# A change to a kernel

A Trainium2 kernel in raw Bass. Each change is traced through the code before it is run; then its result is given, and at the end why.

## The inputs

From the reference program:

~~~python
D_MODEL = 1024
BATCH = 1
SEQ = 256
DEPTH = 2
GRID_W = 64
CTX_LEN = 256
N_MIXERS = 2
N_HYENA = (DEPTH + N_MIXERS - 1) // N_MIXERS
N_MLSTM = DEPTH // N_MIXERS
N_SUB = 3
N_MOD = 3 * N_SUB
D_FF = 2816
NORM_EPS = 1e-6
POS_BASE = 10000.0
HY_ORDER = 2
HY_SHORT = 3
HY_EMB = 33
HY_BANDS = (HY_EMB - 1) // 2
HY_FILT_HIDDEN = 64
HY_DECAY_SLOW = -math.log(1e-2) / 1.5
HY_DECAY_FAST = -math.log(1e-2) / 0.3
ML_INNER = 2 * D_MODEL
ML_HEADS = 4
ML_HEAD_DIM = ML_INNER // ML_HEADS
ML_QKV_BLOCK = 4
ML_CONV = 3
ML_CHUNK = 64
ML_NORM_EPS = 1e-5
ML_FGATE_BIAS_LO = 3.0
ML_FGATE_BIAS_HI = 6.0
kernel_name = 'hyena_mlstm_macaron_dit'
~~~

## The kernel

This version passes the check below. Parts that the changes do not touch are left out, as marked.

~~~python
import math
from contextlib import ExitStack
import numpy as np
import concourse.bass as bass
from concourse import mybir
F32 = mybir.dt.float32
F32R = mybir.dt.float32r
ALU = mybir.AluOpType
ACT = mybir.ActivationFunctionType
P = 128
D = 1024
KT = D // P
CTX = 256
LAT = 256
TOK = CTX + LAT
FF = 2816
FT = FF // P
NFI = FF // 256
NFO = FT // 2
NORM_EPS = 1e-6
BLK = 2048
# ... lines 22 to 26 left out
FILT = 64
EMB = 33
# ... lines 29 to 34 stand in the diff
G_HYIN, G_HYOUT, G_MLUP, G_MLDN = 33, 45, 115, 131
N_BLOCKS = 172
# ... lines 37 to 46 left out
def build(nc, dram):
    at, n_vec = column_places()
    with ExitStack() as ctx:
# ... lines 50 to 55 left out
        def over(name, shape, offset, dt=F32):
            return nc.alloc_sbuf_tensor_at(name, shape, dt, offset=offset)
        def sem(name):
            return ctx.enter_context(nc.semaphore(name))
# ... lines 60 to 67 left out
        ada_at = place[0]
        ada_raw = fixed("ada_raw", [P, 2, 4, 512])
        scr_at = place[0]
        scratch = fixed("scratch", [P, 24, TOK])
        tmp_at = place[0]
        place[0] += 8192
        kst_at = place[0]
# ... lines 75 to 80 stand in the diff
        ones = fixed("ones", [P, P])
        cols4 = fixed("cols4", [P, 2, 4])
        cond_pad = fixed("cond_pad", [P, KT, 32])
# ... lines 84 to 86 left out
        def col(name, i=0, n=1):
            return vec[:, at[name] + i:at[name] + i + n]
# ... lines 89 to 94 stand in the diff
        diag = over("diag", [P, 4, P], nrm + 12288)
        sq_sum = over("sq_sum", [P, TOK], nrm + 14336)
        w3aug = over("w3aug", [P, 4096], scr_at)
# ... lines 98 to 143 left out
        ps = ctx.enter_context(nc.psum_tensor("ps", [P, 8, 512], F32))
        s_const, s_tok, s_pos = sem("const_loaded"), sem("tokens_loaded"), sem("pos_loaded")
        s_mlp, s_w3, s_decay, s_fdft = sem("mlp_loaded"), sem("w3_loaded"), sem("decay_loaded"), sem("filter_dft_loaded")
        s_dft, s_bdt, s_mask, s_out = sem("dft_loaded"), sem("gate_w_loaded"), sem("mask_loaded"), sem("out_stored")
        w_loaded = [sem("w_loaded0"), sem("w_loaded1")]
        w_hi_done, w_lo_done, w_used = sem("w_hi_done"), sem("w_lo_done"), sem("w_used")
# ... lines 150 to 155 stand in the diff
        sq_added, in_free = sem("sq_added"), sem("in_free")
        coef_ready, silu_done, mul_done = sem("coef_ready"), sem("silu_done"), sem("mul_done")
        in_hi, in_lo, y_done = sem("in_hi"), sem("in_lo"), sem("y_done")
        f_pe, f_act, f_dve = sem("filter_pe"), sem("filter_act"), sem("filter_dve")
        pad_zero, pad_ready, conv_step = sem("pad_zero"), sem("pad_ready"), sem("conv_step")
        t_done, t_evac, fwd_done, fwd_evac = sem("t_done"), sem("t_evac"), sem("fwd_done"), sem("fwd_evac")
        pw_done, inv_done, z_done, hy_step = sem("pw_done"), sem("inv_done"), sem("z_done"), sem("hy_step")
        comb_step = sem("comb_step")
        masked = sem("masked")
        bd_loaded = [sem("bd_loaded0"), sem("bd_loaded1")]
        xm_ready, xc_step, xc_ready, xs_done = sem("xm_ready"), sem("xc_step"), sem("xc_ready"), sem("xs_done")
        kq_done, kq_evac, v_done, v_evac, qkv_done = (
            sem("kq_done"), sem("kq_evac"), sem("v_done"), sem("v_evac"), sem("qkv_done"))
        sc_done, sc_evac, z_evac = sem("sc_done"), sem("sc_evac"), sem("z_evac")
        sel_done, row_act, row_dve = sem("sel_done"), sem("row_act"), sem("row_dve")
# ... lines 171 to 201 left out
        def _(sp):
# ... lines 203 to 221 left out
            sp.wait_ge(f_pe, PE_F["im1"])
            sp.dma_start(pos[:], dram["pos"]).then_inc(s_pos, 16)
            sp.wait_ge(f_pe, PE_F["sums1"])
            load_w(0)
            sp.wait_ge(f_pe, PE_F["im2"])
# ... lines 227 to 229 left out
            sp.wait_ge(w_used, G_HYOUT)
            sp.dma_start(dft_h[:], dram["dft_f"]).then_inc(s_dft, 16)
            sp.dma_start(dft_i[:], dram["dft_i"]).then_inc(s_dft, 16)
            load_w(47)
            load_w(48)
            sp.wait_ge(pw_done, 8)
            for kind in range(3):
# ... lines 237 to 243 stand in the diff
                load_w(g)
            sp.wait_ge(qkv_done, 4)
            sp.dma_start(bd[:, 0], dram["bd"][2]).then_inc(bd_loaded[0], 16)
            for g in range(121, 124):
                load_w(g)
            sp.wait_ge(qkv_done, 8)
            sp.dma_start(bd[:, 1], dram["bd"][3]).then_inc(bd_loaded[1], 16)
            load_pairs(124, 4)
            load_w(132)
            sp.wait_ge(w_used, G_MLDN)
            sp.dma_start(mask[:], dram["mask"]).then_inc(s_mask, 16)
            load_pairs(133, 19)
            load_w(171)
            for k in (0, KT // 2):
                sp.wait_ge(out_ready, k + KT // 2)
                sp.dma_start(dram["out"][:, k:k + KT // 2], out_sb[:, k:k + KT // 2]).then_inc(s_out, 16)
            sp.wait_ge(s_out, 32)
        @block.gpsimd
# ... lines 262 to 273 stand in the diff
                hd, jt = it // 2, it % 2
                pool.wait_ge(sc_evac, hd + 1)
                pool.tensor_tensor(score_b[:, hd, jt], score[:, hd, jt, LATC], mask[:, 1, jt], ALU.mult).then_inc(masked, 1)
                pool.wait_ge(masked, 2 * it + 1)
                pool.tensor_tensor(score[:, hd, jt, LATC], score[:, hd, jt, LATC], mask[:, 0, jt],
                                   ALU.mult).then_inc(masked, 1)
        @block.scalar
        def _(act):
            def split_w(g, i=0):
# ... lines 283 to 285 left out
                if g >= 2:
                    act.wait_ge(w_used, g - 1 + 2 * i)
                act.activation(w_hi[:, g % 2, :], w_raw[:, g % 2, :], ACT.Copy).then_inc(w_hi_done, 1)
            def squares(n, cols, tiles=range(KT)):
                if n > 0:
                    act.activation(col("warm"), col("one"), ACT.Sqrt)
                for m in tiles:
                    act.wait_ge(h_ready, 8 * n + m + 1)
# ... lines 294 to 298 left out
            def root(n, cols):
                w = (cols.stop - cols.start) // P
# ... lines 301 to 307 stand in the diff
                        if c.start >= cols.start:
                            last = act.activation(act_hi[:, k, c], tn[:, k % 4, c], ACT.Identity,
                                                  bias=mods[:, 24 * n + k, cd:cd + 1])
                    last.then_inc(uhi_ready, 1)
            def ffn_in(f, cols, first_out):
                g0 = G_FFN[f]
                def step(p, i=0):
                    if p > 0 or f > 0:
                        act.wait_ge(mul_done, NFI * f + p + i)
                    act.wait_ge(w_used, g0 + 2 * p + 1 + 2 * i)
                    act.activation(silu_g[:, :, cols], ps[:, 0:2, cols], ACT.Silu).then_inc(silu_done, 1)
                    split_w(g0 + 2 * p + 2, i)
                    if p == NFI - 1:
                        first_out()
                    split_w(g0 + 2 * p + 3, i)
                step(0)
                with act.Fori(0, NFI - 2) as i:
                    step(1, i)
                step(NFI - 1)
            def out_proj(o, cols, src, first_ready):
                g0, nb = OUT_BLOCKS[o], OUT_N[o]
                def split_in(b, i=0):
                    if b < 2:
                        first_ready(act, b)
                    else:
                        act.wait_ge(w_used, g0 + b - 1 + 2 * i)
                        if o == 1:
                            act.wait_ge(z_done, 8)
                        if o == 4:
                            act.wait_ge(ym_ready, b // 2 + 1)
                    s = 2 * (b % 2)
                    act.activation(act_hi[:, s:s + 2, cols], src(b, i), ACT.Copy).then_inc(in_hi, 1)
                def step(b, i=0):
                    split_w(g0 + b + 2, i)
                    if b + 2 < nb:
                        split_in(b + 2, i)
                def first():
                    split_in(0)
                    split_in(1)
                def rest():
                    loops = 0 if o == 4 else (nb - 3) // 2
                    if loops:
                        with act.Fori(0, loops) as i:
                            step(0, i)
                            step(1, i)
                    for b in range(2 * loops, nb - 1):
                        step(b)
                return first, rest
# ... lines 356 to 396 left out
            act.activation(rnorm[:], rnorm[:], ACT.Sqrt, bias=col("eps_filt")).then_inc(f_act, 1)
            def hidden_tiles(cols):
                return lambda b, i: hidden[:, bass.ds(2 * b + 4 * i, 2), cols]
            def ffn(f, n, cols):
                first, rest = out_proj(n, cols, hidden_tiles(cols), lambda e, b: e.wait_ge(in_free, 2 * f + b + 1))
                ffn_in(f, cols, first)
                rest()
                squares(n + 1, cols)
# ... lines 405 to 410 stand in the diff
            def hy_in(j, i=0):
                for t in range(2):
# ... lines 413 to 415 left out
                    if t == 0:
                        act.wait_ge(w_used, G_HYIN + j + 1 + 2 * i)
                    if j > 0:
                        act.wait_ge(conv_step, 3 * (tile - 1) + 12 * i)
                    act.activation(pad[:, t, :, 1:257],
                                   ps[:, 2 * (j % 2) + t, :].rearrange("p (s n) -> p s n", s=2), ACT.Identity,
                                   bias=vec[:, bass.ds(at["hy_b_in"] + tile + 4 * i, 1)]).then_inc(pad_ready, 1)
# ... lines 423 to 437 left out
            first, rest = out_proj(1, ALLC, lambda b, i: hyp[:, 2 * b:2 * b + 2, :],
# ... lines 439 to 549 left out
            first, rest = out_proj(4, LATC, lambda b, i: ym[:, bass.ds(2 * b + 4 * i, 2), :],
# ... lines 551 to 559 left out
        def _(dve):
# ... lines 561 to 566 left out
            def ada_copy(q):
                dve.wait_ge(ada_used, 2 * q + 2)
                if not isinstance(q, int) or q > 0:
                    dve.wait_ge(ada_cols, q)
                dve.tensor_copy(ada_part[:], ps[:, 4, :]).then_inc(ada_evac, 1)
            def ada_bias(q):
                dve.wait_ge(ada_cols, q + 1)
# ... lines 574 to 587 stand in the diff
                dve.wait_ge(std_ready, n + 1)
                dve.reciprocal(cols4[:, 1, 0:w], cols4[:, 0, 0:w]).then_inc(rstd_ready, 1)
                dve.wait_ge(rstd_ready, n + 1)
# ... lines 591 to 598 stand in the diff
                def lo(k):
                    dve.wait_ge(uhi_ready, 8 * n + k + 1)
                    for c, cd in SEQS:
                        if c.start >= cols.start:
                            last = dve.scalar_tensor_tensor(act_lo[:, k, c], tn[:, k % 4, c],
                                                            mods[:, 24 * n + k, cd:cd + 1],
                                                            act_hi[:, k, c].bitcast(F32), ALU.add, ALU.subtract)
                    last.then_inc(u_ready, 1)
                for k in range(KT):
                    if final:
                        dve.scalar_tensor_tensor(out_sb[:, k, :], h[:, k, cols], col("final_g", k), ps[:, 6, cols],
                                                 ALU.mult, ALU.mult).then_inc(out_ready, 1)
                        continue
                    if k >= 4:
                        dve.wait_ge(u_ready, k - 3 + 8 * n)
                    for c, cd in SEQS:
                        if c.start >= cols.start:
                            last = dve.scalar_tensor_tensor(tn[:, k % 4, c], h[:, k, c], coef_a[:, n, k, cd:cd + 1],
                                                            ps[:, 6, c], ALU.mult, ALU.mult)
                    last.then_inc(tn_ready, 1)
                    if k > 0:
# ... lines 620 to 657 stand in the diff
                    dve.wait_ge(in_hi, IN_BEFORE[o] + b + 1 + 2 * i)
                    s = 2 * (b % 2)
                    dve.tensor_tensor(act_lo[:, s:s + 2, cols], src(b, i), act_hi[:, s:s + 2, cols].bitcast(F32),
                                      ALU.subtract).then_inc(in_lo, 1)
                if o == 1:
                    src = lambda b, i: hyp[:, 2 * b:2 * b + 2, :]
                elif o == 4:
                    src = lambda b, i: ym[:, bass.ds(2 * b + 4 * i, 2), :]
                else:
                    src = lambda b, i: hidden[:, bass.ds(2 * b + 4 * i, 2), cols]
                def step(b, i=0):
                    split_w(g0 + b + 2, i)
                    if b + 2 < nb:
                        split_in(b + 2, src, i)
# ... lines 672 to 678 stand in the diff
                    if loops:
                        with dve.Fori(0, loops) as i:
                            step(0, i)
                            step(1, i)
                    for b in range(2 * loops, nb - 2):
                        step(b)
                    dve.wait_ge(coef_ready, 2 * o + 2)
                    for m in range(KT):
                        dve.wait_ge(y_done, 8 * o + m + 1)
                        for c, cd in SEQS:
                            if c.start >= cols.start:
                                last = dve.scalar_tensor_tensor(h[:, m, c], ps[:, m, c], coef_g[:, o, m, cd:cd + 1],
                                                                h[:, m, c], ALU.mult, ALU.add)
                        last.then_inc(h_ready, 1)
                        if m >= 2:
# ... lines 694 to 703 stand in the diff
            two_pi = 2 * math.pi
# ... lines 705 to 710 left out
            for stage in range(2):
# ... lines 712 to 714 left out
                dve.tensor_scalar(X, ps[0:FILT, 2, 0:256], bias, col("f_freq", stage)[0:FILT],
                                  ALU.add, ALU.mult).then_inc(f_dve, 1)
                dve.wait_ge(f_dve, n + 1)
                dve.tensor_scalar(N, X, 1.0 / two_pi, magic, ALU.mult, ALU.add).then_inc(f_dve, 1)
# ... lines 719 to 725 left out
                dve.scalar_tensor_tensor(X, N, -c3, X, ALU.mult, ALU.add).then_inc(f_dve, 1)
                dve.wait_ge(f_dve, n + 6)
                dve.tensor_scalar(X, X, pi32, -pi32, ALU.min, ALU.max).then_inc(f_dve, 1)
            for u in range(4):
# ... lines 730 to 739 left out
                if u > 0:
# ... lines 741 to 757 stand in the diff
                    for m in range(KT):
                        dve.tensor_tensor(h[:, m, LATC], h[:, m, LATC], pos[:, m, :], ALU.add).then_inc(h_ready, 1)
                if u == 2:
# ... lines 761 to 777 stand in the diff
                def c(first):
                    return vec[:, bass.ds(first + tile + per * i, 1)]
                n = 3 * tile + 3 * per * i
                dve.tensor_scalar(dst, pad[:, t, :, 1:257], c(w0 + wn), c(b0), ALU.mult, ALU.add).then_inc(step_sem, 1)
                dve.wait_ge(step_sem, n + 1)
                dve.scalar_tensor_tensor(dst, pad[:, t, :, 0:256], c(w0), dst, ALU.mult, ALU.add).then_inc(step_sem, 1)
                dve.wait_ge(step_sem, n + 2)
                dve.scalar_tensor_tensor(dst, pad[:, t, :, 2:258], c(w0 + 2 * wn), dst,
                                         ALU.mult, ALU.add).then_inc(step_sem, 1)
# ... lines 787 to 794 left out
            def own(ins):
                steps[0] += 1
                ins.then_inc(hy_step, 1)
# ... lines 798 to 802 left out
            for m in range(KT):
                for c, cd in SEQS:
                    ins = dve.tensor_scalar(h[:, m, c], h[:, m, c], gb[:, m, cd:cd + 1], None, ALU.add)
            own(ins)
            hy_in(1)
            with dve.Fori(0, 5) as i:
# ... lines 809 to 816 stand in the diff
                zr, zi, kr, ki = z[:, 0:2], z[:, 2:4], k[:, 0:2], k[:, 2:4]
# ... lines 818 to 830 left out
                dve.tensor_tensor(zi, zi, pwb[:], ALU.add).then_inc(pw_done, 1)
            def gate(st):
# ... lines 833 to 838 left out
                for ct in range(4):
                    ins = dve.tensor_scalar(gate_t[:, ct], v[:, ct], col("hy_skip", 8 * o + 4 * c + ct), None, ALU.mult)
# ... lines 841 to 843 left out
                for ct in range(4):
                    ins = dve.scalar_tensor_tensor(gate_t[:, ct], ps[:, inv_bank(st) + ct // 2, ct % 2 * 256:ct % 2 * 256 + 256],
# ... lines 846 to 849 left out
                dve.tensor_tensor(v, gate_t[:], x, ALU.mult).then_inc(z_done, 1)
# ... lines 851 to 855 left out
            first, rest = out_proj(1, ALLC)
# ... lines 857 to 866 stand in the diff
                w = w4[:, kind].rearrange("p t (j a) -> p t j a", a=1).to_broadcast([P, IT, 4, 16])
                ins = dve.tensor_tensor(wg4[:, kind], wg4[:, kind], w, ALU.mult)
            ins.then_inc(comb_step, 1)
            dve.wait_ge(comb_step, 1)
            for kind in range(3):
                ins = dve.tensor_tensor(wg4[:, kind, :, 0:2], wg4[:, kind, :, 0:2], wg4[:, kind, :, 2:4], ALU.add)
            ins.then_inc(comb_step, 1)
            dve.wait_ge(comb_step, 2)
            for kind in range(3):
                ins = dve.tensor_tensor(wg4[:, kind, :, 0], wg4[:, kind, :, 0], wg4[:, kind, :, 1], ALU.add)
            ins.then_inc(comb_step, 1)
# ... lines 878 to 884 stand in the diff
            for j in range(8):
# ... lines 886 to 894 left out
                for t in range(2):
                    tile = 2 * j + t
                    dve.wait_ge(xc_ready, tile + 1)
                    dve.tensor_scalar(xs[:, tile, :], xc[:, t, LATC], col("ml_skip", tile), None,
                                      ALU.mult).then_inc(xs_done, 1)
# ... lines 900 to 956 left out
            def gate_heads(g, halves):
                dve.wait_ge(z_evac, 8)
                for half in halves:
                    c0 = 8 * g + 4 * half
# ... lines 961 to 966 left out
            for it in range(8):
# ... lines 968 to 975 left out
                dve.scalar_tensor_tensor(p[:, 0, :], p[:, 0, :], 1.0, score[:, hd, jt, :], ALU.min, ALU.mult,
                                         accum_out=qn[:, 0:1]).then_inc(a_dve, 1)
                dve.wait_ge(a_exp, 2 * it + 2)
                dve.scalar_tensor_tensor(p[:, 1, 0:CTX], p[:, 1, 0:CTX], 1.0, score[:, hd, jt, 0:CTX], ALU.min, ALU.mult,
                                         accum_out=qn[:, 1:2]).then_inc(a_dve, 1)
                dve.scalar_tensor_tensor(p[:, 1, LATC], p[:, 1, LATC], 1.0, score_b[:, hd, jt], ALU.min, ALU.mult,
                                         accum_out=qn_b).then_inc(a_dve, 1)
# ... lines 983 to 1006 left out
            first, rest = out_proj(4, LATC)
# ... lines 1008 to 1013 left out
            ffn(3, 5, LATC)
            norm(6, LATC, final=True)
        @block.tensor
# ... lines 1017 to 1024 stand in the diff
                pe.matmul(out, wh, xl, start=False, stop=False)
                return pe.matmul(out, wl, xh, start=False, stop=stop)
            def in_block(g, i, bank, cols, norm_n=None, frees=False):
# ... lines 1028 to 1031 left out
                for k in range(KT):
# ... lines 1033 to 1046 left out
                    for t in range(2):
                        c = slice(t * P, t * P + P)
                        mm = product(ps[:, bank + t, cols], (wh[:, k, c], wl[:, k, c]),
                                     (act_hi[:, k, cols], act_lo[:, k, cols]), k == 0, k == KT - 1)
# ... lines 1051 to 1065 stand in the diff
                ada_half(q, 1)
            def ada_turn(q):
                pe.wait_ge(ada_evac, q + 1)
                if not isinstance(q, int) or q > 0:
                    pe.wait_ge(ada_mods, q)
                for t in range(4):
# ... lines 1072 to 1130 stand in the diff
                    wl = w_lo[:, sw, :].rearrange("p (k c) -> p k c", c=D)
                    return lambda k, m: ((wh[:, k, m * P:m * P + P], wl[:, k, m * P:m * P + P]),
                                         (act_hi[:, 2 * s + k, cols], act_lo[:, 2 * s + k, cols]))
                def step(b, i=0):
                    pe.wait_ge(w_lo_done, g0 + b + 1 + 2 * i)
                    pe.wait_ge(in_lo, IN_BEFORE[o] + b + 1 + 2 * i)
                    ops = operands(b)
                    order = range(KT)
                    if b == 0:
                        order = {1: (2, 3, 4, 5, 6, 7, 0, 1), 4: (6, 7, 0, 1, 2, 3, 4, 5)}.get(
                            o, (4, 5, 6, 7, 0, 1, 2, 3))
                    turns = [(k, m) for k in range(2) for m in order] if o != 4 or b else \
                        [(k, m) for m in order for k in range(2)]
                    for k, m in turns:
                        if b == 0 and k == 0:
                            if o == 1 and m == 0:
                                pe.wait_ge(z_done, 8)
                            elif o == 4 and m == 6:
                                pe.wait_ge(pv_evac, 8)
                            elif o == 4 and 2 <= m <= 5:
                                if m == 2:
                                    between()
                                pe.wait_ge(ym_step, 2 * m + 6)
                            elif f is not None and m == 0:
                                pe.wait_ge(mul_done, NFI * (f + 1))
                        w, x = ops(k, m)
                        mm = product(ps[:, m, cols], w, x, b == 0 and k == 0, False)
                    mm.then_inc(w_used, 1)
# ... lines 1159 to 1170 left out
                for m in range(KT):
                    for k in range(2):
# ... lines 1173 to 1179 stand in the diff
            pe.matmul(ps[0:FILT, 2, 0:256], fsmall[0:EMB, 0:FILT], fsmall[0:EMB, FILT:FILT + 256],
                      start=True, stop=True).then_inc(f_pe, 1)
            keep_warm(7, 3)
# ... lines 1183 to 1211 left out
            keep_warm(7, 6)
            taps(0)
            keep_warm(7, 2)
# ... lines 1215 to 1224 stand in the diff
                    keep_warm(1, 2)
                    ada_turn(1)
                    keep_warm(1, 2)
                    pe.wait_ge(s_const, 32)
                pe.wait_ge(f_dve, DVE_F[f"all{u}"])
                for ct in range(4):
                    mm = pe.matmul(ps[:, 0, ct:ct + 1], fsq[:, 0, 0, ct * P:ct * P + P], col("one"),
                                   start=True, stop=True)
# ... lines 1233 to 1251 stand in the diff
                in_block(G_HYIN + j, i, 2 * (j % 2), ALLC, 1 if j == 0 else None)
            hy_in(0)
# ... lines 1254 to 1284 left out
            def inverse(st):
# ... lines 1286 to 1288 left out
                for ct in range(4):
                    for q in range(4):
                        mm = pe.matmul(ps[:, inv_bank(st) + ct // 2, ct % 2 * 256:ct % 2 * 256 + 256],
                                       zf[:, (st + 1) % 2, q, ct * P:ct * P + P], dft_i[:, q // 2, q % 2, :],
# ... lines 1293 to 1313 stand in the diff
                in_block(G_MLUP + j, 0, 2 * (j % 2), ALLC if j < 8 else LATC, 4 if j == 0 else None)
            pe.wait_ge(comb_step, 4)
# ... lines 1316 to 1396 left out
            def turn_h(g):
                pe.wait_ge(a_exp, 16)
                for ct in range(8 * g, 8 * g + 8):
                    pe.wait_ge(hn_norm, 2 * (ct // HT + 1))
                    if g == 1:
                        pe.wait_ge(ym_step, 2 * (ct // 2) - 6)
                    for jt in range(2):
                        mm = pe.transpose(ps[:, 2 + ct // 2 % 4, ct % 2 * 256 + jt * P:ct % 2 * 256 + jt * P + P],
                                          ht[jt][:, ct * P:ct * P + P], ident[:])
                    mm.then_inc(hnt_done, 1)
            spread(1)
            turn_p(0)
            for it in range(8):
# ... lines 1410 to 1419 left out
                for q in range(4):
# ... lines 1421 to 1429 stand in the diff
    t = np.arange(n, dtype=f)
# ... lines 1431 to 1449 left out
def lay_out(x, c, ctx, c_ctx, ada_w, ada_b, norm_g, final_g, ffn_w_in, ffn_w_out, hy_w_in, hy_b_in, hy_conv_w,
# ... lines 1451 to 1460 left out
    def ffn_blocks(layer, half):
        w = in_blocks(ffn_w_in[layer, half])
        pairs = np.stack([w[:NFI], w[NFI:]], axis=1).reshape(2 * NFI, P, BLK)
# ... lines 1464 to 1466 left out
    w_stream = np.concatenate(ffn_blocks(0, 0) + [hy_in, out_blocks(hy_w_out[0])] + ffn_blocks(0, 1)
                              + ffn_blocks(1, 0) + [in_blocks(ml_w_up[0]), out_blocks(ml_w_down[0])]
# ... lines 1469 to 1474 stand in the diff
        vec[:, at[name] + i:at[name] + i + a.shape[1]] = a
# ... lines 1476 to 1504 left out
        for cd in range(2):
# ... lines 1506 to 1518 left out
    bd = diag3.reshape(3, HEADS, HT, P, P).transpose(1, 3, 2, 0, 4)
    w4 = np.stack([np.asarray(w)[0].reshape(IT, P, 4) for w in (ml_w_q, ml_w_k, ml_w_v)]).transpose(2, 0, 1, 3)
# ... lines 1521 to 1527 stand in the diff
        "wg4": wg4, "w4": w4, "bd": bd, "mask": const["mask"],
    }
def kernel(**inputs):
# ... lines 1531 to 1534 left out
    dram = {k: nc.dram_tensor(k + "_dram", a.shape, mybir.dt.from_np(a.dtype), kind="ExternalInput").ap()
            for k, a in arrays.items()}
    dram["out"] = nc.dram_tensor("out_dram", (P, KT, LAT), F32, kind="ExternalOutput").ap()
# ... lines 1538 to 1541 left out
~~~

## The check

Each version is built for the chip and then run in the instruction-level simulator with its race detector on. The run must end, and the outputs must be finite and agree with the reference within bounds. A version can fail by a data race, a semaphore race, a deadlock, NaN or inf, wrong values, a read of memory that it has not written, or a refusal by the build. The simulator fills memory that was never written with NaN and refuses most reads of bytes that still belong to an earlier tile.

## Change 1, to the kernel above

~~~diff
--- before.py
+++ after.py
@@ -29,6 +29,8 @@
 BANDS = (EMB - 1) // 2
 NSUB = 6
 ADA_PAIRS = 6
+ADA_FIRST = 24
+ADA_TILES = 144 - ADA_FIRST
 ALLC, LATC = slice(0, TOK), slice(CTX, TOK)
 SEQS = ((slice(0, CTX), 0), (slice(CTX, TOK), 1))
 G_FFN = [0, 49, 82, 139]
@@ -75,6 +77,7 @@
         place[0] += 32768
         vec = fixed("vec", [P, n_vec])
         mods = fixed("mods", [P, 144, 2])
+        mod_cols = mods[:].rearrange("p a b -> p (a b)")
         coef_a = fixed("coef_a", [P, NSUB, KT, 2])
         coef_g = fixed("coef_g", [P, NSUB, KT, 2])
         ident = fixed("ident", [P, P])
@@ -89,6 +92,9 @@
         hidden = scratch
         silu_g = over("silu_g", [P, 2, TOK], tmp_at)
         ada_part = over("ada_part", [P, 512], tmp_at + 4096)
+        cond_bc = over("cond_bc", [P, 2, D], ada_at)
+        ada_w = over("ada_w", [P, 2, D], ada_at + 8192)
+        ada_prod = over("ada_prod", [P, D], scr_at + FT * TOK * 4)
         nrm = scr_at + 32768
         tn = over("tn", [P, 4, TOK], nrm)
         sq = over("sq", [P, 2, TOK], nrm + 8192)
@@ -150,6 +156,9 @@
         ada_loaded = [sem("ada_loaded0"), sem("ada_loaded1")]
         ada_used, ada_evac, ada_cols, ada_mods = sem("ada_used"), sem("ada_evac"), sem("ada_cols"), sem("ada_mods")
         cond_zero, cond_ready = sem("cond_zero"), sem("cond_ready")
+        cond_loaded, cond_rows = sem("cond_rows_loaded"), sem("cond_rows_ready")
+        adaw_loaded = [sem("adaw_loaded0"), sem("adaw_loaded1")]
+        adaw_used, mods_ready = sem("adaw_used"), sem("mods_ready")
         h_ready, sq_ready, ss_done, std_ready = sem("h_ready"), sem("sq_ready"), sem("ss_done"), sem("std_ready")
         rstd_ready, diag_ready, rb_ready = sem("rstd_ready"), sem("diag_ready"), sem("rb_ready")
         tn_ready, uhi_ready, u_ready = sem("tn_ready"), sem("uhi_ready"), sem("u_ready")
@@ -237,7 +246,7 @@
                 sp.dma_start(wg4[:, kind], dram["wg4"][kind]).then_inc(s_bdt, 16)
             sp.dma_start(w4[:], dram["w4"]).then_inc(s_bdt, 16)
             load_pairs(49, 33)
-            sp.wait_ge(ada_used, 2 * ADA_PAIRS * NSUB)
+            sp.wait_ge(adaw_used, 2 * ADA_TILES)
             sp.dma_start(bd[:, 0], dram["bd"][0]).then_inc(bd_loaded[0], 16)
             sp.dma_start(bd[:, 1], dram["bd"][1]).then_inc(bd_loaded[1], 16)
             for g in range(115, 121):
@@ -262,12 +271,21 @@
         def _(pool):
             for s in range(2):
                 pool.dma_start(ada_raw[:, s], dram["ada_stream"][s]).then_inc(ada_loaded[s], 16)
-            with pool.Fori(1, ADA_PAIRS * NSUB) as q:
+            for q in range(1, ADA_PAIRS):
                 for s in range(2):
                     pool.wait_ge(ada_used, 2 * q - 1 + s)
-                    pool.dma_start(ada_raw[:, s],
-                                   dram["ada_stream"][bass.ds(2 * q + s, 1)].rearrange("a p k n -> (a p) k n")
-                                   ).then_inc(ada_loaded[s], 16)
+                    pool.dma_start(ada_raw[:, s], dram["ada_stream"][2 * q + s]).then_inc(ada_loaded[s], 16)
+            pool.wait_ge(ada_used, 2 * ADA_PAIRS)
+            pool.dma_start(cond_bc[:].rearrange("p c k -> p (c k)"),
+                           dram["cond_rows"].to_broadcast([P, 2 * D])).then_inc(cond_loaded, 16)
+            for s in range(2):
+                pool.dma_start(ada_w[:, s], dram["ada_rows"][s]).then_inc(adaw_loaded[s], 16)
+            with pool.Fori(1, ADA_TILES // 2) as q:
+                for s in range(2):
+                    pool.wait_ge(adaw_used, 4 * q - 2 + 2 * s)
+                    pool.dma_start(ada_w[:, s],
+                                   dram["ada_rows"][bass.ds(2 * q + s, 1)].rearrange("a p k -> (a p) k")
+                                   ).then_inc(adaw_loaded[s], 16)
             pool.wait_ge(s_mask, 16)
             pool.wait_ge(row_dve, ROW["g"])
             for it in range(8):
@@ -301,7 +319,10 @@
                 act.wait_ge(ss_done, n + 1)
                 act.activation(cols4[:, 0, 0:w], ps[:, 0, 0:w], ACT.Sqrt, bias=col("eps_norm")).then_inc(std_ready, 1)
             def affine(n, cols):
-                act.wait_ge(ada_mods, ADA_PAIRS * n + 2)
+                if n == 0:
+                    act.wait_ge(ada_mods, 2)
+                else:
+                    act.wait_ge(mods_ready, n)
                 for k in range(KT):
                     act.wait_ge(tn_ready, 8 * n + k + 1)
                     for c, cd in SEQS:
@@ -405,6 +426,8 @@
             root(0, ALLC)
             affine(0, ALLC)
             split_w(1)
+            act.wait_ge(cond_loaded, 16)
+            act.activation(cond_bc[:], cond_bc[:], ACT.Silu).then_inc(cond_rows, 1)
             ffn(0, 0, ALLC)
             affine(1, ALLC)
             split_w(G_HYIN + 1)
@@ -574,14 +597,31 @@
                 b = vec[:, bass.ds(at["ada_b"] + 4 * q, 4)].rearrange("p (a b) -> p a b", b=1)
                 dve.tensor_tensor(mods[:, bass.ds(4 * q, 4), :], ps[:, 5, 0:8].rearrange("p (a b) -> p a b", b=2),
                                   b.to_broadcast([P, 4, 2]), ALU.add).then_inc(ada_mods, 1)
+            def ada_tile(c, i=0):
+                s = c % 2
+                dve.wait_ge(adaw_loaded[s], 16 * (c // 2 + 1) + 32 * i)
+                if c > 0:
+                    dve.wait_ge(adaw_used, 2 * c - 1 + 8 * i)
+                for cd in range(2):
+                    dve.scalar_tensor_tensor(ada_w[:, s] if cd else ada_prod[:], ada_w[:, s], 1.0, cond_bc[:, cd],
+                                             ALU.mult, ALU.mult,
+                                             accum_out=mod_cols[:, bass.ds(2 * (ADA_FIRST + c) + cd + 8 * i, 1)]
+                                             ).then_inc(adaw_used, 1)
             def coefs(n):
-                dve.wait_ge(ada_mods, ADA_PAIRS * (n + 1))
+                if n == 0:
+                    dve.wait_ge(ada_mods, ADA_PAIRS)
+                else:
+                    dve.wait_ge(adaw_used, 48 * n)
+                    m = mods[:, 24 * n:24 * n + 24, :]
+                    b = col("ada_b", 24 * n, 24).rearrange("p (a b) -> p a b", b=1).to_broadcast([P, 24, 2])
+                    dve.tensor_tensor(m, m, b, ALU.add).then_inc(mods_ready, 1)
+                    dve.wait_ge(mods_ready, n)
                 g = col("norm_g", 8 * n, 8).rearrange("p (a b) -> p a b", b=1).to_broadcast([P, KT, 2])
                 dve.scalar_tensor_tensor(coef_a[:, n], mods[:, 24 * n + 8:24 * n + 16, :], 1.0, g,
                                          ALU.add, ALU.mult).then_inc(coef_ready, 1)
                 dve.tensor_scalar(coef_g[:, n], mods[:, 24 * n + 16:24 * n + 24, :], 1.0 if n % 3 == 1 else 0.5,
                                   None, ALU.mult).then_inc(coef_ready, 1)
-            def norm(n, cols, final=False, pair=None):
+            def norm(n, cols, final=False):
                 w = (cols.stop - cols.start) // P
                 if n > 0:
                     split_w(NORM_BLOCKS[n])
@@ -591,8 +631,6 @@
                 dve.tensor_tensor(diag[:, 0:w, :], ident[:].rearrange("p (a c) -> p a c", a=1).to_broadcast([P, w, P]),
                                   cols4[:, 1, 0:w].rearrange("p (t a) -> p t a", a=1).to_broadcast([P, w, P]),
                                   ALU.mult).then_inc(diag_ready, 1)
-                if pair is not None:
-                    ada_copy(pair)
                 dve.wait_ge(rb_ready, n + 1)
                 if not final:
                     dve.wait_ge(coef_ready, 2 * n + 2)
@@ -620,38 +658,39 @@
                         lo(k - 1)
                 if not final:
                     lo(KT - 1)
-                if pair is not None:
-                    ada_bias(pair)
             def add_squares(n, m, cols):
                 dve.wait_ge(sq_ready, 8 * n + m + 1)
                 if m > 1:
                     dve.wait_ge(sq_added, 7 * n + m - 1)
                 dve.tensor_tensor(sq_sum[:, cols], sq[:, 0, cols] if m == 1 else sq_sum[:, cols],
                                   sq[:, m % 2, cols], ALU.add).then_inc(sq_added, 1)
-            def ffn_in(f, cols, first_out, q0=0, n_ada=0):
+            def ffn_in(f, cols, first_out, c0=0, n_ada=0):
                 g0 = G_FFN[f]
                 def step(p, i=0, ada=False):
                     split_w(g0 + 2 * p + 2, i)
                     if p == NFI - 1:
                         first_out()
                     if ada:
-                        ada_copy(q0 + p + i)
+                        ada_tile(c0 + 4 * p, i)
+                        ada_tile(c0 + 4 * p + 1, i)
                     dve.wait_ge(silu_done, NFI * f + p + 1 + i)
                     dve.wait_ge(w_used, g0 + 2 * p + 2 + 2 * i)
                     dve.tensor_tensor(hidden[:, bass.ds(2 * p + 2 * i, 2), cols], silu_g[:, :, cols],
                                       ps[:, 2:4, cols], ALU.mult).then_inc(mul_done, 1)
                     split_w(g0 + 2 * p + 3, i)
                     if ada:
-                        ada_bias(q0 + p + i)
+                        ada_tile(c0 + 4 * p + 2, i)
+                        ada_tile(c0 + 4 * p + 3, i)
                 step(0, 0, n_ada > 0)
-                if n_ada > 1:
-                    with dve.Fori(0, n_ada - 1) as i:
+                inner = min(n_ada, NFI - 1)
+                if inner > 1:
+                    with dve.Fori(0, inner - 1) as i:
                         step(1, i, True)
-                first = max(n_ada, 1)
+                first = max(inner, 1)
                 if first < NFI - 1:
                     with dve.Fori(0, NFI - 1 - first) as i:
                         step(first, i)
-                step(NFI - 1)
+                step(NFI - 1, 0, n_ada == NFI)
             def out_proj(o, cols):
                 g0, nb = OUT_BLOCKS[o], OUT_N[o]
                 def split_in(b, src, i=0):
@@ -672,7 +711,9 @@
                 def first():
                     split_in(0, src)
                     split_in(1, src)
-                def rest():
+                def rest(late=()):
+                    for c in late:
+                        ada_tile(c)
                     if o < 5:
                         coefs(o + 1)
                     loops = 0 if o == 4 else (nb - 3) // 2
@@ -694,10 +735,12 @@
                             add_squares(o + 1, m - 1, cols)
                     add_squares(o + 1, KT - 1, cols)
                 return first, rest
-            def ffn(f, n, cols, q0=0, n_ada=0):
+            def ffn(f, n, cols, c0=0, n_ada=0):
                 first, rest = out_proj(n, cols)
-                ffn_in(f, cols, first, q0, n_ada)
-                rest()
+                if n_ada:
+                    dve.wait_ge(cond_rows, 1)
+                ffn_in(f, cols, first, c0, n_ada)
+                rest(range(c0 + 4 * NFI, c0 + 4 * NFI + 4) if n_ada == NFI else ())
             dve.memset(cond_pad[:], 0.0).then_inc(cond_zero, 1)
             dve.memset(fmlp[FILT:FILT + 1, 3, :], 1.0).then_inc(f_dve, 1)
             dve.wait_ge(s_mlp, 32)
@@ -741,17 +784,17 @@
                     dve.wait_ge(f_pe, PE_F[f"im{u - 1}"])
                 dve.tensor_tensor(fsd[:, 0], fk[:, 0], fk[:, 1], ALU.add).then_inc(f_dve, 1)
                 dve.tensor_tensor(fsd[:, 1], fk[:, 0], fk[:, 1], ALU.subtract).then_inc(f_dve, 1)
-                if u > 0:
+                if u == 0:
+                    ada_copy(0)
+                if u < 3:
                     ada_bias(2 * u)
-                else:
-                    ada_copy(0)
-                    ada_bias(0)
-                ada_copy(2 * u + 1)
+                    ada_copy(2 * u + 1)
                 dve.wait_ge(f_act, ACT_F[f"squares{u}"])
                 dve.tensor_tensor(fsq[:, 0], fsq[:, 0], fsq[:, 1], ALU.add).then_inc(f_dve, 1)
                 dve.wait_ge(f_dve, DVE_F[f"half{u}"])
                 dve.tensor_tensor(fsq[:, 0, 0], fsq[:, 0, 0], fsq[:, 0, 1], ALU.add).then_inc(f_dve, 1)
-                ada_bias(2 * u + 1)
+                if u < 3:
+                    ada_bias(2 * u + 1)
                 if u == 2:
                     dve.wait_ge(s_tok, 16)
                     dve.wait_ge(s_pos, 16)
@@ -761,17 +804,17 @@
                     for m in range(1, 4):
                         add_squares(0, m, ALLC)
                     split_w(0)
-                ada_copy(2 * u + 2)
+                if u < 2:
+                    ada_copy(2 * u + 2)
             for m in range(4, KT):
                 add_squares(0, m, ALLC)
-            ada_bias(8)
             dve.wait_ge(f_act, ACT_F["std"])
             dve.reciprocal(rnorm[:], rnorm[:]).then_inc(f_dve, 1)
             coefs(0)
-            norm(0, ALLC, pair=9)
+            norm(0, ALLC)
             split_w(1)
-            ffn(0, 0, ALLC, q0=10, n_ada=8)
-            norm(1, ALLC, pair=18)
+            ffn(0, 0, ALLC, c0=0, n_ada=NFI)
+            norm(1, ALLC)
             split_w(G_HYIN + 1)
             dve.memset(pad[:], 0.0).then_inc(pad_zero, 1)
             def conv(dst, t, w0, wn, b0, tile, i, per, step_sem):
@@ -809,8 +852,6 @@
                 hy_in(2, i)
                 hy_in(3, i)
             dve.wait_ge(conv_step, 72)
-            ada_copy(19)
-            ada_bias(19)
             def pointwise(st):
                 o, c = st // 4, st % 2
                 z, k = zf[:, (st + 1) % 2], kst[:, o, :, c * 512:c * 512 + 512]
@@ -857,10 +898,10 @@
             first()
             gate(7)
             rest()
-            norm(2, ALLC, pair=20)
+            norm(2, ALLC)
             split_w(G_FFN[1] + 1)
-            ffn(1, 2, ALLC, q0=21, n_ada=9)
-            norm(3, ALLC, pair=30)
+            ffn(1, 2, ALLC, c0=48, n_ada=NFI)
+            norm(3, ALLC)
             split_w(G_FFN[2] + 1)
             dve.wait_ge(s_bdt, 64)
             for kind in range(3):
@@ -878,7 +919,7 @@
             dve.wait_ge(comb_step, 3)
             dve.tensor_tensor(w_comb[:, :, 0], wg4[:, 0, :, 0], wg4[:, 1, :, 0], ALU.add)
             dve.tensor_copy(w_comb[:, :, 1], wg4[:, 2, :, 0]).then_inc(comb_step, 1)
-            ffn(2, 3, ALLC, q0=31, n_ada=5)
+            ffn(2, 3, ALLC, c0=96, n_ada=6)
             norm(4, ALLC)
             split_w(G_MLUP + 1)
             dve.memset(pad[:], 0.0).then_inc(pad_zero, 1)
@@ -1017,8 +1058,9 @@
         def _(pe):
             def keep_warm(bank, n):
                 for _ in range(n):
-                    pe.matmul(ps[0:32, bank, 0:256], cond_pad[:, 0, :], cond_pad[:].rearrange("p k c -> p (k c)"),
-                              start=True, stop=True)
+                    mm = pe.matmul(ps[0:32, bank, 0:256], cond_pad[:, 0, :],
+                                   cond_pad[:].rearrange("p k c -> p (k c)"), start=True, stop=True)
+                return mm
             def product(out, w, x, start, stop):
                 (wh, wl), (xh, xl) = w, x
                 pe.matmul(out, wh, xh, start=start, stop=False)
@@ -1051,15 +1093,13 @@
                     if frees and k in (1, 3):
                         mm.then_inc(in_free, 1)
                 mm.then_inc(w_used, 1)
-            def ada_half(q, s, block_done=False):
+            def ada_half(q, s):
                 if s == 0 and (not isinstance(q, int) or q > 0):
                     pe.wait_ge(ada_evac, q)
                 pe.wait_ge(ada_loaded[s], 16 * q + 16)
                 for k in range(4):
                     mm = pe.matmul(ps[32 * k:32 * k + 32, 4, :], cond_pad[:, 4 * s + k, :], ada_raw[:, s, k, :],
                                    start=s == 0, stop=s == 1)
-                    if k == 0 and block_done:
-                        mm.then_inc(w_used, 1)
                 mm.then_inc(ada_used, 1)
             def ada_pair(q):
                 ada_half(q, 0)
@@ -1072,59 +1112,43 @@
                     mm = pe.matmul(ps[:, 5, 2 * t:2 * t + 2], ada_part[:, t * P:t * P + P], col("cond_sel", 0, 2),
                                    start=True, stop=True)
                 mm.then_inc(ada_cols, 1)
-            def square_sums(n, cols, block_done=False):
+            def square_sums(n, cols):
                 pe.wait_ge(sq_added, 7 * n + KT - 1)
                 for t in range((cols.stop - cols.start) // P):
                     c = slice(cols.start + t * P, cols.start + t * P + P)
                     mm = pe.matmul(ps[:, 0, t:t + 1], sq_sum[:, c], col("mean_w"), start=True, stop=True)
-                    if block_done:
-                        mm.then_inc(w_used, 1)
-                        block_done = False
                 mm.then_inc(ss_done, 1)
             def rms_rows(n, cols):
                 pe.wait_ge(diag_ready, n + 1)
                 w = (cols.stop - cols.start) // P
                 pe.matmul(ps[:, 6, cols], ones[:], diag[:, 0:w, :], start=True, stop=True).then_inc(rb_ready, 1)
-            def chain(n, cols, pair):
-                if pair is not None:
-                    pe.wait_ge(h_ready, 8 * n + 5)
-                    ada_half(pair, 0, block_done=True)
-                    ada_half(pair, 1)
+            def chain(n, cols):
+                pe.wait_ge(h_ready, 8 * n + 6)
+                keep_warm(5, 3).then_inc(w_used, 1)
                 pe.wait_ge(h_ready, 8 * n + 8)
-                keep_warm(7, 2 if pair is not None else 3)
-                square_sums(n, cols, block_done=pair is None)
+                keep_warm(7, 3)
+                square_sums(n, cols)
                 keep_warm(7, 5)
                 rms_rows(n, cols)
-                if pair is not None:
-                    ada_turn(pair)
-                keep_warm(7, 2 if pair is not None else 3)
-            def ffn_in(f, n, cols, q0=0, n_ada=0):
+                keep_warm(7, 3)
+            def ffn_in(f, n, cols):
                 g0 = G_FFN[f]
-                def step(p, i=0, ada=False):
+                def step(p, i=0):
                     if p > 0:
                         pe.wait_ge(silu_done, NFI * f + p + i)
                     in_block(g0 + 2 * p, i, 0, cols, n if p == 0 else None)
-                    if ada:
-                        ada_pair(q0 + p + i)
                     if p > 0:
                         pe.wait_ge(mul_done, NFI * f + p + i)
                     in_block(g0 + 2 * p + 1, i, 2, cols, frees=p == NFI - 1)
-                    if ada:
-                        ada_turn(q0 + p + i)
-                step(0, 0, n_ada > 0)
-                if n_ada > 1:
-                    with pe.Fori(0, n_ada - 1) as i:
-                        step(1, i, True)
-                first = max(n_ada, 1)
-                if first < NFI - 1:
-                    with pe.Fori(0, NFI - 1 - first) as i:
-                        step(first, i)
+                step(0)
+                with pe.Fori(0, NFI - 2) as i:
+                    step(1, i)
                 step(NFI - 1)
-            def out_proj(o, cols, pairs, pair=None, between=None):
+            def out_proj(o, cols, between=None):
                 g0, nb = OUT_BLOCKS[o], OUT_N[o]
                 f = {0: 0, 2: 1, 3: 2, 5: 3}.get(o)
-                if pairs:
-                    pe.wait_ge(ada_mods, pairs)
+                if o == 0:
+                    pe.wait_ge(ada_mods, ADA_PAIRS)
                 def operands(b):
                     s, sw = b % 2, (g0 + b) % 2
                     wh = w_hi[:, sw, :].rearrange("p (k c) -> p k c", c=D)
@@ -1173,7 +1197,7 @@
                         w, x = ops(k, m)
                         mm = product(ps[:, m, cols], w, x, False, k == 1)
                     mm.then_inc(y_done, 1)
-                chain(o + 1, cols, pair)
+                chain(o + 1, cols)
             pe.wait_ge(cond_ready, 1)
             keep_warm(7, 1)
             pe.wait_ge(s_mlp, 32)
@@ -1215,10 +1239,11 @@
             ada_half(0, 1)
             keep_warm(7, 3)
             for u in range(4):
-                if u > 0:
+                if u in (1, 2):
                     ada_pair(2 * u + 1)
                 spectrum(u, 0)
-                ada_turn(2 * u + 1 if u > 0 else 0)
+                if u < 3:
+                    ada_turn(2 * u + 1 if u > 0 else 0)
                 spectrum(u, 1)
                 if u == 0:
                     ada_pair(1)
@@ -1233,19 +1258,20 @@
                 mm.then_inc(f_pe, 1)
                 if u < 2:
                     keep_warm(1, 2 + 4 * u)
-                ada_pair(2 * u + 2)
+                if u < 2:
+                    ada_pair(2 * u + 2)
                 if u < 3:
                     taps(u + 1)
+                if u < 2:
                     ada_turn(2 * u + 2)
             pe.wait_ge(f_act, ACT_F["sums3"])
-            ada_turn(8)
+            keep_warm(1, 4)
             square_sums(0, ALLC)
-            ada_pair(9)
+            keep_warm(7, 6)
             rms_rows(0, ALLC)
-            ada_turn(9)
-            keep_warm(7, 2)
-            ffn_in(0, 0, ALLC, q0=10, n_ada=8)
-            out_proj(0, ALLC, 18, 18)
+            keep_warm(7, 4)
+            ffn_in(0, 0, ALLC)
+            out_proj(0, ALLC)
             def hy_in(j, i=0):
                 if j >= 2:
                     pe.wait_ge(pad_ready, 2 * j - 2 + 4 * i)
@@ -1293,21 +1319,18 @@
                                        start=q == 0, stop=q == 3)
                 mm.then_inc(inv_done, 1)
             turn(0)
-            ada_pair(19)
             for st in range(9):
                 if st < 7:
                     turn(st + 1)
-                if st == 0:
-                    ada_turn(19)
                 if st < 8:
                     forward(st)
                 if st > 0:
                     inverse(st - 1)
-            out_proj(1, ALLC, 20, 20)
-            ffn_in(1, 2, ALLC, q0=21, n_ada=9)
-            out_proj(2, ALLC, 30, 30)
-            ffn_in(2, 3, ALLC, q0=31, n_ada=5)
-            out_proj(3, ALLC, 36)
+            out_proj(1, ALLC)
+            ffn_in(1, 2, ALLC)
+            out_proj(2, ALLC)
+            ffn_in(2, 3, ALLC)
+            out_proj(3, ALLC)
             def up(j):
                 if 2 <= j <= 9:
                     pe.wait_ge(xm_ready, 2 * j - 2)
@@ -1421,9 +1444,9 @@
                     mm = pe.matmul(ps[:, 7 - 7 * (it % 2), :], pt[:, it % 2, q, :], v_tok[:, q, hd * DH:(hd + 1) * DH],
                                    start=q == 0, stop=q == 3)
                 mm.then_inc(pv_done, 1)
-            out_proj(4, LATC, 0, between=lambda: turn_h(1))
+            out_proj(4, LATC, between=lambda: turn_h(1))
             ffn_in(3, 5, LATC)
-            out_proj(5, LATC, 0)
+            out_proj(5, LATC)
 def constants():
     f = np.float32
     n = CTX
@@ -1469,6 +1492,8 @@
                               + ffn_blocks(1, 1))
     assert w_stream.shape[0] == N_BLOCKS
     ada_stream = np.asarray(ada_w).reshape(2, 2, 4, P, -1, 512).transpose(0, 4, 1, 3, 2, 5).reshape(-1, P, 4, 512)
+    ada_rows = np.asarray(ada_w).transpose(0, 2, 1).reshape(-1, P, D)[ADA_FIRST:]
+    cond_rows = np.stack([np.asarray(c_ctx), np.asarray(c)[0]]).reshape(1, 2 * D)
     vec = np.zeros((P, n_vec), f)
     def put(name, a, i=0):
         a = np.asarray(a).reshape(-1, P).T
@@ -1521,7 +1546,8 @@
     wg4 = np.repeat(np.asarray(ml_w_gate)[0].reshape(3, IT, 32, 1, 4, 16), 4, axis=3).reshape(3, IT, P, 4, 16)
     wg4 = wg4.transpose(0, 2, 1, 3, 4)
     return {
-        "w_stream": w_stream, "ada_stream": ada_stream, "vec": vec, "ident": np.eye(P, dtype=f),
+        "w_stream": w_stream, "ada_stream": ada_stream[:2 * ADA_PAIRS], "ada_rows": ada_rows,
+        "cond_rows": cond_rows, "vec": vec, "ident": np.eye(P, dtype=f),
         "ones": np.ones((P, P), f), "fsmall": fsmall, "dft_f": const["dft_f"], "dft_i": const["dft_i"],
         "w3aug": np.concatenate([np.asarray(hy_f_w3)[0], np.asarray(hy_f_b3)]),
         "log_decay": np.asarray(hy_log_decay).reshape(1, -1), "tokens": tokens, "pos": const["pos"],
~~~

### Trace

1. Hunks in order.
 - Constants: ADA_FIRST=24, ADA_TILES=120.
 - `mod_cols`: flat view of `mods`.
 - `cond_bc`, `ada_w` laid over `ada_raw`; `ada_prod` over the end of `scratch`.
 - Six new semaphores.
 - SP: `bd` wait becomes `adaw_used` ≥ 240.
 - Pool: ada pairs 1..5, then `cond_rows`, then 120 row tiles in two slots.
 - ACT: `affine` waits changed; Silu of `cond_bc` in place.
 - DVE: `ada_tile`, new `coefs`, `norm` without pairs, `ffn_in` with tiles, `late` tiles, shorter filter loop.
 - PE: fewer ada pairs, `chain` with `keep_warm(5, 3)` carrying `w_used`, simpler `ffn_in` and `out_proj`.
 - Host: `ada_rows`, `cond_rows`.

2. Bytes. `ada_raw` is 2·4·512·4 = 16384. `cond_bc` takes bytes 0..8191 and `ada_w` 8192..16383, so both fit. Scratch is 24·2048 = 49152; `ada_prod` starts at 22·2048 = 45056 and ends at 49152. `diag` is at 32768+12288 = 45056 and `sq_sum` at 47104: `ada_prod` covers both. `hidden` uses rows 0..21 and is not touched.

3. Does `ada_prod` hit a live `diag` or `sq_sum`? Their last reader is PE, in `rms_rows` and `square_sums`. DVE passes `dve.wait_ge(rb_ready, n + 1)` in `norm` before any tile of the following ffn, and `rms_rows` comes after `square_sums` on PE, where matmuls complete in program order. Next write of `sq_sum` is in `rest`, after `late` and `coefs`, and `add_squares` first waits `sq_ready`, which ACT gives after `h_ready` from later DVE instructions. Next `diag` is later still. Both sides are ordered.

4. Filter-phase pairs by hand. PE: u=0 turns 0, pair 1, turn 1, pair 2, turn 2; u=1 pair 3, turn 3, pair 4, turn 4; u=2 pair 5, turn 5; u=3 none. DVE: u=0 copy 0, bias 0, copy 1, bias 1, copy 2; u=1 bias 2, copy 3, bias 3, copy 4; u=2 bias 4, copy 5, bias 5. They match, `ada_mods` ends at 6, mods 0..23 filled. `affine(0)` needs tiles 0..7, hence 2 pairs; `coefs(0)` waits 6.

5. Pool's reuse of `ada_raw`: pairs 0..5 give `ada_used` = 12, and `pool.wait_ge(ada_used, 2 * ADA_PAIRS)` precedes the cond and row loads. The last matmul of each half carries the increment. The overlay is ordered.

6. Row ring. Tile t in slot t%2 finishes at `adaw_used` = 2t+2. Load of tile 2q+s waits 4q-2+2s: q=1, s=0 gives 2 (tile 0 done); q=1, s=1 gives 4; q=59, s=1 gives 236 (tile 117 done). Correct. One DMA is in flight per semaphore, so full counts of 16 are meaningful, as the Trainium skill's DMA page asks.

7. DVE `ada_tile`. Load wait 16(c//2+1)+32i: c=4, i=0 gives 48, the third tile in slot 0; i=1 (c=8) gives 80, the fifth. Columns advance by 8 per trip = four tiles times two. The wait 2c-1+8i means the previous tile's cd=0 write of `ada_prod` is complete. Within a tile, cd=0 only reads `ada_w[:, s]`, and cd=1 reads the same view and overwrites it in place element by element, with no wait between the two; cd=1 reads nothing that cd=0 wrote. Both inputs start at partition 0, all in SBUF, shapes [P, 1024]. The same `accum_out` form stands in the printed attention code.

8. Trip counts. n_ada=11: inner=10, step 0, loop p=1..9, first=10 so no second loop, step 10 with ada: 44 tiles, then late 44..47. ffn(1): 48..91 and 92..95. ffn(2): n_ada=6, inner=6, p=0..5, tiles 96..119, then a loop p=6..9, step 10 plain. f=3: inner=0, first=1, nine trips. Total 120.

9. `coefs(n)` needs mods 24n..24n+23 = tiles 24(n-1)..24n-1, count 48n. n=1: 48 of 96 issued; n=2: 96; n=3: 144 of 192; n=4: 192 of 240; n=5: 240. No wait exceeds what has been issued earlier on the same queue. The bias add raises `mods_ready` to n, DVE waits it before reading `mods`, and ACT `affine(n)` waits it too. Later tiles write other columns.

10. Could the Silu hang? ACT waits `cond_loaded` after `affine(0)`. Pool needs only `ada_used` 12, all from the filter phase. DVE waits `cond_rows` after `norm(0)`, whose `lo` needs only ACT's earlier `uhi_ready`. No cycle. The Silu finishes before any tile reads `cond_bc`.

11. SP `bd`: tile 119 is in ffn(2) step 5, and `load_pairs(49,33)` supplies blocks up to 114, so 240 is reached. `cond_bc` and `ada_w` are then dead. The declaration of `bd` is left out; if it overlays `ada_raw`, this wait protects it.

12. `chain(n)`: `keep_warm(5, 3)` writes bank 5, the output of m=5. Is DVE done with it? o=n-1 adds `h_ready` 8n+m+1, so 8n+6 means m=5 has been read. Bank 7 follows 8n+8. The last block's `w_used` now comes after 8n+6. ACT's last step waits `w_used` g0+nb-1, one before it, and from other engines DVE's loop for m=0..5 needs only `y_done` and `sq_ready`. No cycle. Exactly one increment per chain remains.

13. Banks 4 and 5 before out_proj(0): `pe.wait_ge(ada_mods, ADA_PAIRS)` covers DVE's reads. Later projections have no ada reader left. In the prologue, `keep_warm(1, 4)` and `keep_warm(7, 6)` come after `ACT_F["sums3"]`. Which banks `spectrum` and `taps` use is left out. The old code already wrote bank 6 at that point, and bank 1 is written mid-loop right after the sums; what DVE or ACT still reads there cannot be seen.

14. Host: `ada_w` transposed to (2, 9216, 1024), reshaped to 144 tiles, cut at 24: tile c is mods row 24+c, layer-major as `ada_stream` is. `cond_rows` has context first, matching `SEQS` cd=0. Stacking needs `c_ctx` as a vector of 1024; its shape is not printed. The source broadcast only repeats reads, which the DMA page allows.

15. Removed waits: `ada_copy(19)` with its PE pair and turn, and pairs 18, 20, 30, go on all engines together; `ada_stream` is cut to 12, equal to the 12 loads.

16. Weighing: no fault was found. The riskiest new access is `ada_prod` over `diag` and `sq_sum`, closed by `dve.wait_ge(rb_ready, n + 1)`. Remaining doubt lies in the unseen prologue banks and the shape of `c_ctx`. The forecast is that the version passes.

Verdict before the run: it passes the check (chance of passing: 87 in 100).

### Result

The version passed the check. It also gave the right result on a Trainium2 chip.

## Why change 1 passed

A near version failed with a data race:

~~~text
RaceCondition: Single-core race (core 0)
WRITE(ada_prod_71) without proper synchronization with prior op WRITE(ada_prod_71) which is DVE instruction #116, but this WRITE is only synchronized with DVE instructions through #113.
[cut]
~~~

From that version to this one:

~~~diff
--- before.py
+++ after.py
@@ -247,5 +247,5 @@
             sp.dma_start(w4[:], dram["w4"]).then_inc(s_bdt, 16)
             load_pairs(49, 33)
-            sp.wait_ge(adaw_used, ADA_TILES)
+            sp.wait_ge(adaw_used, 2 * ADA_TILES)
             sp.dma_start(bd[:, 0], dram["bd"][0]).then_inc(bd_loaded[0], 16)
             sp.dma_start(bd[:, 1], dram["bd"][1]).then_inc(bd_loaded[1], 16)
@@ -283,5 +283,5 @@
             with pool.Fori(1, ADA_TILES // 2) as q:
                 for s in range(2):
-                    pool.wait_ge(adaw_used, 2 * q - 1 + s)
+                    pool.wait_ge(adaw_used, 4 * q - 2 + 2 * s)
                     pool.dma_start(ada_w[:, s],
                                    dram["ada_rows"][bass.ds(2 * q + s, 1)].rearrange("a p k -> (a p) k")
@@ -601,13 +601,16 @@
                 s = c % 2
                 dve.wait_ge(adaw_loaded[s], 16 * (c // 2 + 1) + 32 * i)
+                if c > 0:
+                    dve.wait_ge(adaw_used, 2 * c - 1 + 8 * i)
                 for cd in range(2):
-                    ins = dve.scalar_tensor_tensor(ada_prod[:], ada_w[:, s], 1.0, cond_bc[:, cd], ALU.mult, ALU.mult,
-                                                   accum_out=mod_cols[:, bass.ds(2 * (ADA_FIRST + c) + cd + 8 * i, 1)])
-                ins.then_inc(adaw_used, 1)
+                    dve.scalar_tensor_tensor(ada_w[:, s] if cd else ada_prod[:], ada_w[:, s], 1.0, cond_bc[:, cd],
+                                             ALU.mult, ALU.mult,
+                                             accum_out=mod_cols[:, bass.ds(2 * (ADA_FIRST + c) + cd + 8 * i, 1)]
+                                             ).then_inc(adaw_used, 1)
             def coefs(n):
                 if n == 0:
                     dve.wait_ge(ada_mods, ADA_PAIRS)
                 else:
-                    dve.wait_ge(adaw_used, 24 * n)
+                    dve.wait_ge(adaw_used, 48 * n)
                     m = mods[:, 24 * n:24 * n + 24, :]
                     b = col("ada_b", 24 * n, 24).rearrange("p (a b) -> p a b", b=1).to_broadcast([P, 24, 2])
~~~

The easiest place to break is `ada_prod`. One [P, D] buffer takes the discarded product of every tile's first instruction, 120 times, all on DVE.

In the near version both instructions of a tile wrote `ada_prod[:]`, and no wait on an earlier DVE instruction stood between those writes. The message reports just that: a WRITE of `ada_prod_71` against a prior WRITE, DVE instruction #116, while the later one was synchronized only through #113. Program order on DVE did not satisfy the race detector; that rule comes from the message.

Two lines cure it here. `ada_w[:, s] if cd else ada_prod[:]` leaves one `ada_prod` write per tile and sends the second product onto the tile itself. `dve.wait_ge(adaw_used, 2 * c - 1 + 8 * i)` holds tile c until the count reaches 2c-1, which includes the first instruction of tile c-1, its only writer of `ada_prod`. For c=1 that is 1; for c=4, i=1 (tile 8) it is 15.

As each instruction now increments, the other counts double consistently: Pool waits `4 * q - 2 + 2 * s`, `coefs` waits `48 * n`, SP waits `2 * ADA_TILES` = 240. The passing run shows the set is consistent. The chip run gave the right result; whether the near version would fail on a chip is not run.

The trace in hindsight. The forecast was right. Step 7 decided it: it read 2c-1+8i as the completion of the previous tile's `ada_prod` write, an order the near version lacked, as it lacked one between the two writes inside a tile. Step 16 instead named `ada_prod` over `diag` and `sq_sum` as the riskiest access, a different hazard on the same buffer. Step 14's "layer-major as `ada_stream` is" holds, since both arrays keep the layer as the outermost axis, and so does its conclusion, tile c at row 24+c. Steps 11 and 13 rested on left-out lines: the declaration of `bd` and the banks used by `spectrum` and `taps`. Step 14 left the shape of `c_ctx` open. The passing run settles the bank and shape doubts for this check; it does not show where `bd` lies.

To carry over. When successive VectorE instructions discard their product into one shared buffer, check that each write waits on a count that includes the previous writer; and when increments per tile double, recount every wait on that semaphore.
